# A change to a kernel

A Trainium2 kernel in Tile. Each change is traced through the code before it is run; then its result is given, and at the end why.

## The inputs

From the reference program:

~~~python
D_MODEL = 1024
BATCH = 1
SEQ = 1024
DEPTH = 2
N_MIXERS = 2
A_HEADS = 8
A_HEAD_DIM = 128
A_WIDTH = A_HEADS * A_HEAD_DIM
A_KV_LATENT = 256
IDX_HEADS = 8
IDX_DIM = 64
TOPK_MAX = 256
Q_BLOCK = 128
A_IN_COLS = A_WIDTH + A_KV_LATENT + IDX_HEADS * IDX_DIM + IDX_DIM + IDX_HEADS + A_WIDTH
B_HEADS = 4
B_WIDTH = 2 * D_MODEL
B_V_DIM = B_WIDTH // B_HEADS
B_QK_DIM = B_V_DIM // 2
B_QK_COLS = 2 * B_HEADS * B_QK_DIM
CONV_WIDTH = 4
CHUNK = 64
B_IN_COLS = B_QK_COLS + B_WIDTH + 2 * B_HEADS + B_WIDTH + B_WIDTH
N_A_LAYERS = (DEPTH + 1) // 2
N_B_LAYERS = DEPTH // 2
DEEPNORM_ALPHA = (2 * DEPTH) ** 0.25
DEEPNORM_BETA = (8 * DEPTH) ** -0.25
NORM_EPS = 1e-5
kernel_name = "dsa_mlstm_interleaved_deepnorm"
_drawn_inputs = setup_inputs
def setup_inputs(seed: int = 0) -> dict:
    key = jax.random.key(seed)
    ks = jax.random.split(key, 20)
    f32 = jnp.float32
    def nrm(k, shape, scale):
        return jax.random.normal(k, shape, f32) * scale
    nA, nB = N_A_LAYERS, N_B_LAYERS
    return {
        "x": nrm(ks[0], (BATCH, SEQ, D_MODEL), 1.0),
        "a_w_in": nrm(ks[1], (nA, D_MODEL, A_IN_COLS), D_MODEL ** -0.5),
        "a_kv_norm_g": 1.0 + nrm(ks[2], (nA, A_KV_LATENT), 0.02),
        "a_w_uk": nrm(ks[3], (nA, A_HEADS, A_HEAD_DIM, A_KV_LATENT), A_KV_LATENT ** -0.5),
        "a_w_uv": nrm(ks[4], (nA, A_HEADS, A_KV_LATENT, A_HEAD_DIM), A_KV_LATENT ** -0.5),
        "a_w_out": nrm(ks[5], (nA, A_WIDTH, D_MODEL), A_WIDTH ** -0.5 * DEEPNORM_BETA),
        "a_ln_g": 1.0 + nrm(ks[6], (nA, D_MODEL), 0.02),
        "a_ln_b": nrm(ks[7], (nA, D_MODEL), 0.02),
        "b_w_in": nrm(ks[8], (nB, D_MODEL, B_IN_COLS), D_MODEL ** -0.5),
        "b_i_bias": nrm(ks[9], (nB, B_HEADS), 0.1),
        "b_f_bias": jnp.linspace(3.0, 6.0, B_HEADS, dtype=f32)[None, :] + nrm(ks[10], (nB, B_HEADS), 0.1),
        "b_conv_w": nrm(ks[11], (nB, CONV_WIDTH, B_QK_COLS), CONV_WIDTH ** -0.5),
        "b_conv_b": nrm(ks[12], (nB, B_QK_COLS), 0.02),
        "b_head_norm_g": 1.0 + nrm(ks[13], (nB, B_HEADS, B_V_DIM), 0.02),
        "b_w_out": nrm(ks[14], (nB, B_WIDTH, D_MODEL), B_WIDTH ** -0.5 * DEEPNORM_BETA),
        "b_ln_g": 1.0 + nrm(ks[15], (nB, D_MODEL), 0.02),
        "b_ln_b": nrm(ks[16], (nB, D_MODEL), 0.02),
    }
def setup_inputs(seed=0):
    import zlib
    import numpy as np
    out = dict(_drawn_inputs(seed))
    spreads = {}
    factors = {'a_kv_norm_g': 8.0,
     'a_ln_g': 2.698,
     'b_i_bias': 200.0,
     'b_conv_b': 47.271,
     'b_head_norm_g': 85.546,
     'b_ln_g': 23.449,
     'b_ln_b': 23.425,
     'a_ln_b': 3.792}
    for name, (base, spread) in spreads.items():
        noise = np.random.default_rng([zlib.crc32(name.encode()), seed]).standard_normal(out[name].shape)
        drawn = base * np.exp(spread * noise) if base else spread * noise
        out[name] = __import__('jax').numpy.asarray(drawn.astype(out[name].dtype))
    for name, factor in factors.items():
        out[name] = (out[name] * factor).astype(out[name].dtype)
    return out
~~~

## The kernel

This version passes the check below. Parts that the changes do not touch are left out, as marked.

~~~python
from contextlib import ExitStack
import numpy as np
import concourse.bacc as bacc
import concourse.bass as bass
import concourse.tile as tile
from concourse import mybir
from concourse._compat import with_exitstack
from concourse.masks import make_identity
F32 = mybir.dt.float32
F32R = mybir.dt.float32r
BF16 = mybir.dt.bfloat16
I32 = mybir.dt.int32
AF = mybir.ActivationFunctionType
OP = mybir.AluOpType
T, D = 1024, 1024
NB = 8
# ... lines 17 to 21 left out
B_H, B_QK, B_V = 4, 256, 512
# ... lines 23 to 25 left out
def trunk(ctx, tc, I, out):
    nc = tc.nc
    PE, DVE, ACT, POOL, SP = nc.tensor, nc.vector, nc.scalar, nc.gpsimd, nc.sync
    consts = ctx.enter_context(tc.tile_pool(name="consts", bufs=1))
    dram = ctx.enter_context(tc.tile_pool(name="dram", bufs=1, space=bass.MemoryType.DRAM))
    ps = ctx.enter_context(tc.tile_pool(name="ps", bufs=1, space=bass.MemoryType.PSUM))
    xp = ctx.enter_context(tc.tile_pool(name="xp", bufs=16))
    wctx = ExitStack()
    wp = wctx.enter_context(tc.tile_pool(name="wp", bufs=3))
    def ps_a(name="pa"):
        return ps.tile([128, 512], F32, name=name, tag="a", bufs=4)
    def ps_y(name="py"):
        return ps.tile([128, 2, 512], F32, name=name, tag="y", bufs=2)
    def slab(name, dt=F32, shape=(128, 1024)):
        return xp.tile(list(shape), dt, name=name, tag="x", bufs=16)
    def f32(ap):
        return ap.bitcast(F32)
    def split_sb(src, h, l, eng=None):
        ACT.activation(h, src, AF.Copy)
        (eng or DVE).tensor_tensor(l, src, f32(h), op=OP.subtract)
    def mm3(o, sh, sl, mh, ml, start, stop):
        PE.matmul(o, lhsT=sh, rhs=mh, start=start, stop=False)
        PE.matmul(o, lhsT=sh, rhs=ml, start=False, stop=False)
        PE.matmul(o, lhsT=sl, rhs=mh, start=False, stop=stop)
    def load_w(src, shape, pool_l=False):
        st = wp.tile(list(shape), F32, name="w_st", tag="st", bufs=2)
# ... lines 52 to 57 left out
    ident = consts.tile([128, 128], F32, name="ident")
# ... lines 59 to 72 left out
    actx = ExitStack()
    ap_ = actx.enter_context(tc.tile_pool(name="ap", bufs=1))
# ... lines 75 to 87 left out
    for k in range(8):
        xs = ap_.tile([128, 1024], F32, name="xs", tag="p", bufs=4)
        st = wp.tile([128, 456], F32, name="w_st", tag="st", bufs=2)
        wh = wp.tile([128, 456], F32R, name="w_h", tag="wh", bufs=3)
        wl = wp.tile([128, 456], F32R, name="w_l", tag="wl", bufs=3)
# ... lines 93 to 108 left out
    def proj_T(src, pool_l=False):
        wh, wl = load_w(src, [128, 8, 128], pool_l)
# ... lines 111 to 157 left out
    def scores(b):
        n = 128 * (b + 1)
        nch = 1 if n <= 512 else 2
        w = n // nch
        for ch in range(nch):
            o = slice(ch * w, ch * w + w)
            for h in range(8):
                a = ps_a("sc")
                q = qs[h][:, b * 128:b * 128 + 128]
                PE.matmul(a[:, :w], lhsT=q, rhs=KH[:, o], start=True, stop=False)
                PE.matmul(a[:, :w], lhsT=q, rhs=KL[:, o], start=False, stop=True)
                if h % 2 == 0:
                    r2 = ap_.tile([128, 2, 512], F32, name="r", tag="z", bufs=2)
                r = r2[:, h % 2, :]
                ACT.activation(r[:, :w], a[:, :w], AF.Relu)
                if h == 0:
                    DVE.tensor_scalar(M[b][:, o], r[:, :w], wcol[:, b, h:h + 1], None, op0=OP.mult)
                else:
                    DVE.scalar_tensor_tensor(M[b][:, o], r[:, :w], wcol[:, b, h:h + 1], M[b][:, o],
                                             op0=OP.mult, op1=OP.add)
        POOL.affine_select(M[b][:, n - 128:n], M[b][:, n - 128:n], pattern=[[-1, 128]],
                           compare_op=OP.is_ge, fill=FILL, base=0, channel_multiplier=1)
# ... lines 180 to 220 left out
    def sel_final(g):
# ... lines 222 to 241 left out
        for i, b in enumerate(blocks):
            w = 128 * (b + 1)
            eq, pf = (wide()[:, :w] for _ in range(2))
# ... lines 245 to 253 left out
    def ckv_a():
        w = [load_w(I["w_ckv"][i], [128, 4, 256], True) for i in range(2)]
        for tp in range(4):
            if tp % 2 == 0:
                ckf.append(ap_.tile([128, 4, 256], F32, name="ckf", tag="z", bufs=2))
            a = ps_a("ck")
            for j in range(2):
                t = slice((2 * tp + j) * 128, (2 * tp + j) * 128 + 128)
                for k in range(8):
                    wh, wl = w[k // 4]
# ... lines 264 to 270 left out
    def ckv_b():
# ... lines 272 to 279 left out
        for tp in range(4):
# ... lines 281 to 286 left out
            for ct in range(2):
                src = at[:, ct * 256:ct * 256 + 256]
# ... lines 289 to 313 left out
    def v_piece(p, i):
        uh, ul = uw[p]
        half, sp = divmod(i, 2)
# ... lines 317 to 319 left out
        vh, vl = V[p][half]
# ... lines 321 to 334 left out
    def q_split(h, eng=POOL):
        qh, ql = slab("qh", F32R), slab("ql", F32R)
# ... lines 337 to 344 left out
    def soft(h, g):
        slope = 2.0 ** -(h + 1)
        qh, ql = qsp[h]
        kh, kl = kT[h]
        P = []
        for b in (2 * g, 2 * g + 1):
# ... lines 351 to 368 left out
            DVE.tensor_tensor_reduce(pv, y[:, :nch, :w],
                                     M[b][:].rearrange("p (a b) -> p a b", a=nch), -slope, 3e38,
                                     op0=OP.add, op1=OP.min, accum_out=mx[:])
            ACT.activation(p[:, :n], p[:, :n], AF.Exp, bias=mx[:, 0:1], scale=-1.0,
# ... lines 373 to 375 left out
            P.append(p)
        PR[h, g] = P
    def attend(h, g):
        P = PR.pop((h, g))
        o = ps_a("po")
        vt = V[h // 2]
        hd = slice((h % 2) * 128, (h % 2) * 128 + 128)
        for jp in range(g + 1):
            a = ps_a("pt")
            last = jp == g
            for j in range(2):
                for e in range(2):
                    if last and j == 1 and e == 0:
                        continue
                    s = (2 * jp + j) * 128
                    PE.transpose(a[:, j * 256 + e * 128:j * 256 + e * 128 + 128],
                                 P[e][:, s:s + 128], ident[:])
            th = ap_.tile([128, 512], F32R, name="pth", tag="th", bufs=4)
            tl = ap_.tile([128, 512], F32R, name="ptl", tag="tl", bufs=4)
            s = slice(0, 256 if last else 512)
            ACT.activation(th[:, s], a[:, s], AF.Copy)
            DVE.tensor_tensor(tl[:, s], a[:, s], f32(th[:, s]), op=OP.subtract)
            if last:
                pf = ap_.tile([128, 128], F32, name="pf", tag="pf", bufs=3)
                ACT.activation(pf[:], a[:, 384:512], AF.Copy)
            for j in range(1 if last else 2):
                st = 2 * jp + j
                vh, vl = (v[:, st % 4, hd] for v in vt[st // 4])
                js = slice(j * 256, j * 256 + 256)
                PE.matmul(o[:, :256], lhsT=vh, rhs=th[:, js], start=st == 0, stop=False)
                PE.matmul(o[:, :256], lhsT=vh, rhs=tl[:, js], start=False, stop=False)
                if last:
                    PE.matmul(o[:, 128:256], lhsT=Vf[h // 2][:, g, hd], rhs=pf[:], start=False, stop=False)
                PE.matmul(o[:, :256], lhsT=vl, rhs=th[:, js], start=False, stop=last)
        t = slice(g * 256, g * 256 + 256)
        DVE.tensor_tensor(og[h][:, t], o[:, :256], og[h][:, t], op=OP.mult)
    for i, b in enumerate((7, 4, 3, 6, 2, 5)):
        scores(b)
# ... lines 414 to 425 left out
    for g, (blocks, on_act) in groups.items():
# ... lines 427 to 435 left out
    steps = [(h, g) for h in range(8) for g in range(4)]
    extra = [[] for _ in steps]
    for h in range(1, 8):
        extra[4 * h - 3] += [lambda h=h: q_split(h), lambda h=h: z_load(h), lambda h=h: k_unit(h)]
    for p in range(1, 4):
        extra[8 * p - 5].append(lambda p=p: load_u(p))
        for i in range(4):
            extra[8 * p - 4 + i].append(lambda p=p, i=i: v_piece(p, i))
    soft(*steps[0])
    soft(*steps[1])
    for i, (h, g) in enumerate(steps):
        if i + 2 < len(steps):
            soft(*steps[i + 2])
        attend(h, g)
        for f in extra[i]:
            f()
    actx.close()
    x2ctx = ExitStack()
    x2p = x2ctx.enter_context(tc.tile_pool(name="x2p", bufs=16))
    lctx = ExitStack()
    lp = lctx.enter_context(tc.tile_pool(name="lp", bufs=1))
    lnA = consts.tile([128, 2, 8], F32, name="lnA")
    SP.dma_start(lnA[:], I["a_lnT"])
    W = []
    for k in range(8):
        st = wp.tile([128, 1024], F32, name="w_st", tag="st", bufs=2)
        SP.dma_start(st[:], I["a_w_out"][k])
        h, l = slab("woh", F32R), slab("wol", F32R)
# ... lines 464 to 471 stand in the diff
        for i in range(2):
            DVE.bn_stats(st[:, i, :], r[:, i * 512:i * 512 + 512])
        DVE.bn_aggr(mv[:], st[:].rearrange("p a b -> p (a b)"))
        DVE.tensor_scalar(mv[:, 1:2], mv[:, 1:2], EPS, None, op0=OP.add)
        rs = rsqrt(mv[:, 1:2], 1, pool, pre + "r")
        return mv, rs
    for b in range(NB):
        t = slice(b * 128, b * 128 + 128)
        xr = lp.tile([128, 1024], F32, name="xr", tag="xr", bufs=1)
        SP.dma_start(xr[:], I["x"][t, :])
        oh = wp.tile([128, 8, 128], F32R, name="oh", tag="wh", bufs=3)
        ol = wp.tile([128, 8, 128], F32R, name="ol", tag="wl", bufs=3)
        for h in range(8):
            split_sb(og[h][:, t], oh[:, h, :], ol[:, h, :], POOL)
        y = ps_y("yo")
        for h, hf in ([(h, hf) for h in range(8) for hf in range(2)] if b < 2 else
                      [(h, hf) for hf in range(2) for h in range(8)]):
                n = slice(hf * 512, hf * 512 + 512)
                mm3(y[:, hf, :], oh[:, h, :], ol[:, h, :], W[h][0][:, n], W[h][1][:, n], h == 0, h == 7)
        r = lp.tile([128, 1024], F32, name="r", tag="r", bufs=2)
        DVE.scalar_tensor_tensor(r[:], xr[:], ALPHA, y[:].rearrange("p a b -> p (a b)"),
                                 op0=OP.mult, op1=OP.add)
        mv, rs = ln_stats(r, lp, "la")
        DVE.tensor_scalar(r[:], r[:], mv[:, 0:1], rs[:, 0:1], op0=OP.subtract, op1=OP.mult)
        SP.dma_start(xh_dram[b], r[:])
        for c4 in range(2):
            a = ps_a("xt")
            for c in range(4):
                PE.transpose(a[:, c * 128:c * 128 + 128], r[:, (c4 * 4 + c) * 128:(c4 * 4 + c) * 128 + 128],
                             ident[:])
            for c in range(4):
# ... lines 503 to 512 stand in the diff
    vb = vctx.enter_context(tc.tile_pool(name="vb", bufs=1, side="right"))
    bp = bctx.enter_context(tc.tile_pool(name="bp", bufs=1, side="right"))
    X_dram = dram.tile([B_H, NB, 128, 2312], F32, name="X_dram")
    qk_dram = dram.tile([B_H, 128, 4, 1024], F32, name="qk_dram")
    G_dram = dram.tile([B_H, NB, 128, 4, 128], F32, name="G_dram")
    D_dram = dram.tile([B_H, 128, 1024], F32, name="D_dram")
    row_dram = dram.tile([2, B_H, 1024], F32, name="row_dram")
    r_dram = dram.tile([NB, 128, 1024], F32, name="r_dram")
    dec_dram = dram.tile([B_H, NB], F32, name="dec_dram")
    conv_w = consts.tile([128, 16, 4], F32, name="conv_w")
    SP.dma_start(conv_w[:], I["conv_w"])
    conv_b = consts.tile([128, 16], F32, name="conv_b")
    SP.dma_start(conv_b[:], I["conv_b"])
    hn_g = consts.tile([128, 16], F32, name="hn_g")
    SP.dma_start(hn_g[:], I["hn_g"])
    bias = consts.tile([36, 1], F32, name="bias")
    SP.dma_start(bias[:], I["if_bias"])
    one_zero = consts.tile([128, 4], F32, name="one_zero")
    POOL.memset(one_zero[:, 0:1], 1.0)
    POOL.memset(one_zero[:, 1:4], 0.0)
    acol = consts.tile([128, NB, B_H], F32, name="acol")
    emcol = consts.tile([128, NB, B_H], F32, name="emcol")
    wscol = consts.tile([128, NB, B_H], F32, name="wscol")
    dec = consts.tile([128, B_H, NB], F32, name="dec")
    GC, GV = [], []
    def gates():
        y = [ps_a("yg") for _ in range(2)]
        for c in range(NB):
            PE.transpose(y[c // 4][:36, (c % 4) * 128:(c % 4) * 128 + 128], GC[0][:, c, :], ident[:])
        li = bp.tile([4, 1024], F32, name="li", tag="li")
        small = consts.tile([4, 2 * NB], F32, name="small")
        for i in range(2):
            ACT.activation(li[:, i * 512:i * 512 + 512], y[i][0:4], AF.Identity, bias=bias[0:4, 0:1])
        R = [bp.tile([36, 1024], F32, name=f"f{i}", tag=f"f{i}") for i in range(5)]
        F = [r[32:36, :] for r in R]
        fx, e, u, d, zz = F
        for i in range(2):
            ACT.activation(fx[:, i * 512:i * 512 + 512], y[i][32:36], AF.Identity,
                           bias=bias[32:36, 0:1])
        ACT.activation(e, fx, AF.Abs)
        ACT.activation(e, e, AF.Exp, scale=-1.0)
        DVE.tensor_scalar(u, e, 1.0, None, op0=OP.add)
        DVE.tensor_scalar(d, u, 1.0, None, op0=OP.subtract)
        ACT.activation(u, u, AF.Ln)
        DVE.scalar_tensor_tensor(zz, d, 0.0, e, op0=OP.is_equal, op1=OP.mult)
        DVE.tensor_scalar(d, d, 1e-30, None, op0=OP.max)
        DVE.reciprocal(d, d)
        DVE.tensor_tensor(u, u, e, op=OP.mult)
        DVE.tensor_tensor(u, u, d, op=OP.mult)
        DVE.tensor_tensor(u, u, zz, op=OP.add)
        lf, m, b, A, keep = (r[0:4, :] for r in R)
        DVE.scalar_tensor_tensor(fx, fx, 0.0, u, op0=OP.min, op1=OP.subtract)
# ... lines 565 to 567 left out
        DVE.tensor_tensor_scan(m, lf, li[:], 0.0, op0=OP.add, op1=OP.max)
        DVE.tensor_tensor_scan(b, keep, lf, 0.0, op0=OP.mult, op1=OP.add)
        DVE.tensor_tensor(A, m, b, op=OP.subtract)
        DVE.tensor_tensor(li[:], li[:], b, op=OP.subtract)
# ... lines 572 to 575 left out
        DVE.tensor_tensor(g.rearrange("p (c t) -> p c t", c=NB), A.rearrange("p (c t) -> p c t", c=NB),
                          mprev[:, :, None].to_broadcast([4, NB, 128]), op=OP.subtract)
        ACT.activation(g, g, AF.Exp, scale=-1.0)
        ACT.activation(m, m, AF.Exp, scale=-1.0)
        dr = small[:, NB:2 * NB]
        DVE.tensor_copy(dr, g.rearrange("p (c t) -> p c t", c=NB)[:, :, 127])
        SP.dma_start(row_dram[0], A)
        SP.dma_start(row_dram[1], g)
        SP.dma_start(dec_dram[:], dr)
        GV.extend([li, m])
    def gate_cols():
        li, m = GV
        a = ps_a("gt")
        for i, src in enumerate((li, m)):
            for c in range(NB):
                PE.transpose(a[:, (i * 8 + c) * 4:(i * 8 + c) * 4 + 4], src[:, c * 128:c * 128 + 128],
                             ident[0:4, 0:4])
        DVE.tensor_copy(acol[:], a[:, 0:32].rearrange("p (c h) -> p c h", c=NB))
        DVE.tensor_copy(emcol[:], a[:, 32:64].rearrange("p (c h) -> p c h", c=NB))
    def gate_tables():
# ... lines 596 to 602 stand in the diff
            POOL.affine_select(Av, Av, pattern=[[0, NB], [1, 128]], compare_op=OP.is_ge, fill=BIG, base=0,
                               channel_multiplier=-1)
            for c in range(NB):
                ACT.activation(Av[:, c, :], Av[:, c, :], AF.Exp, scale=-1.0, bias=acol[:, c, h:h + 1])
# ... lines 607 to 629 stand in the diff
            POOL.memset(G[:, :, 4:32], 0.0)
        h, j0 = divmod(c0, 512)
# ... lines 632 to 647 stand in the diff
            DVE.tensor_tensor(vl[:, :, :, 0:256], yv, f32(vh[:, :, :, 0:256]), op=OP.subtract)
            for j in range(2):
                ACT.activation(vh[:, j, :, 256:258], oz, AF.Copy)
                ACT.activation(vl[:, j, :, 256:258], oz, AF.Copy, scale=0.0)
            for o, v in ((VO, vh), (VO + 516, vl)):
                o += 258 * j0
                SP.dma_start(X_dram[h][2 * tp:2 * tp + 2, :, o:o + 258 * nj].rearrange("b p n -> p b n"),
                             f32(v[:].rearrange("p b j n -> p b (j n)")))
            if nv < n:
                for i in range(2):
# ... lines 658 to 719 stand in the diff
            h, l = ((x[:] if e is None else x[:, e]) for x in g)
            for k in range(4):
                c = slice(k * 128, k * 128 + 128)
                mm3(o, h[:, c], l[:, c], *TT[right, k], k == 0, k == 3)
            return o
        def plus(self, u, p):
# ... lines 726 to 731 stand in the diff
            ACT.activation(self.u1[:], p, AF.Copy)
        def s2(self):
            self.out(0, 0, self.u1[:], self.product(ps_a("p2")[:], "A12", "B21"))
        def s6(self):
            self.u2 = self.plus(self.u1, self.product(ps_a("p6")[:], "S2", "T2"))
        def s5(self):
            self.y = ps_y("ys")
            self.product(self.y[:, 0], "S1", "T1")
        def s7(self):
            self.u3 = self.plus(self.u2, self.product(ps_a("p7")[:], "S3", "T3"))
            self.out(1, 1, self.u3[:], self.y[:, 0])
        def s4(self):
            self.out(1, 0, self.u3[:], self.product(ps_a("p4")[:], "A22", "T4"))
        def s3(self):
            u = self.u2[:]
            DVE.tensor_tensor(u, u, self.product(self.y[:, 1], "S4", "B22"), op=OP.add)
            self.out(0, 1, u, self.y[:, 0])
            self.post()
    def row_tile(name):
        return sp.tile([128, 1024], F32, name=name, tag="y", bufs=5)
    SG = {}
    def o_pair(h, i, n):
        t = SG[h, i] = []
        def out(r, c, a, p):
            if not t:
                t.extend([row_tile("sg"), row_tile("sg")])
            d = t[r][:, c * 512:c * 512 + 512]
            DVE.tensor_tensor(d, a, p, op=OP.add)
            ACT.activation(d, d, AF.Sigmoid)
        return Pair(I["w_o"], 4 * h + 2 * i, n, out, lambda: None)
    def z_pair(h, i, n):
        def out(r, c, a, p):
            t = SG[h, i]
            vt = 2 * i + r
            d = t[r][:, c * 512:c * 512 + 512]
            z = sa.tile([128, 512], F32, name="z", tag="z", bufs=1)
            DVE.tensor_tensor(z[:], a, p, op=OP.add)
            ACT.activation(z[:], z[:], AF.Silu)
            DVE.scalar_tensor_tensor(d, z[:], hn_g[:, 4 * h + vt:4 * h + vt + 1], d,
                                     op0=OP.mult, op1=OP.mult)
        def post():
            for r, t in enumerate(SG.pop((h, i))):
                SP.dma_start(G_dram[h][:, :, 2 * i + r, :].rearrange("c p t -> p c t"),
                             t[:].rearrange("p (c t) -> p c t", c=NB))
        return Pair(I["w_z1"], 4 * h + 2 * i, n, out, post)
    def qk_pair(h, i, n):
        t = []
        def out(r, c, a, p):
            if not t:
                t.extend([row_tile("yq"), row_tile("yq")])
            DVE.tensor_tensor(t[r][:, c * 512:c * 512 + 512], a, p, op=OP.add)
        def post():
            for r, y in enumerate(t):
                w = 4 * h + 2 * i + r
                acc = row_tile("acc")
                ACT.activation(acc[:], y[:], AF.Identity, scale=conv_w[:, w, 3:4], bias=conv_b[:, w:w + 1])
                for j in range(1, 4):
                    DVE.scalar_tensor_tensor(acc[:, j:], y[:, 0:1024 - j], conv_w[:, w, 3 - j:4 - j],
                                             acc[:, j:], op0=OP.mult, op1=OP.add)
# ... lines 791 to 903 stand in the diff
        DVE.tensor_scalar(t_[:], t_[:], ALPHA, None, op0=OP.mult)
# ... lines 905 to 911 stand in the diff
        num = ps_y("num")
        for j in range(2):
            mm3(num[:, j, :258], x[0], x[1], vh[:, j, :], vl[:, j, :], True, c == 0)
        if c:
            Cf, Ch, Cl = ST[h]
            for j in range(2):
                for i in range(2):
                    mm3(num[:, j, :258], x[2 + i], x[4 + i], Ch[:, i, j, :], Cl[:, i, j, :], False, i == 1)
        ACT.activation(hr[:, e, :, :], num[:, :, :258], AF.Copy)
        ACT.activation(num[:, :, :256], num[:, :, :256], AF.Square, accum_out=ss[:, e:e + 1])
    def m_update(h, c):
        x, vh, vl, G = IN[h, c]
        if c == NB - 1:
            return
        if c == 0:
            ST[h] = (mp.tile([128, 2, 2, 258], F32, name="Cf", tag="Cf", bufs=2),
                     mp.tile([128, 2, 2, 258], F32R, name="Ch", tag="Ch", bufs=2),
                     mp.tile([128, 2, 2, 258], F32R, name="Cl", tag="Cl", bufs=2))
        Cf, Ch, Cl = ST[h]
        dc = dec[:, h, c:c + 1]
        for i in range(2):
            u = ps_y("up")
            for j in range(2):
                mm3(u[:, j, :258], x[6 + i], x[8 + i], vh[:, j, :], vl[:, j, :], True, True)
            if c == 0:
                ACT.activation(Cf[:, i], u[:, :, :258], AF.Copy)
            else:
                DVE.scalar_tensor_tensor(Cf[:, i], Cf[:, i], dc, u[:, :, :258], op0=OP.mult, op1=OP.add)
            split_sb(Cf[:, i], Ch[:, i], Cl[:, i])
    def m_den(hp, c, hr, ss):
        den = mp.tile([128, 2], F32, name="den", tag="den", bufs=2)
# ... lines 943 to 946 left out
        DVE.tensor_tensor(den[:], den[:], ss[:], op=OP.add)
        DVE.tensor_scalar(den[:], den[:], 1.0 / B_V, None, op0=OP.mult)
        rs = rsqrt(den[:], 2, mp, "mr")
        for e in range(2):
            ACT.activation(hr[:, e, :, 0:256], hr[:, e, :, 0:256], AF.Copy, scale=rs[:, e:e + 1])
    def m_tail(h, c, hr):
        G = IN.pop((h, c))[3]
        e = h % 2
        at = ps_a("hT")
        for vt in range(4):
            PE.transpose(at[:, vt * 128:vt * 128 + 128],
                         hr[:, e, vt // 2, (vt % 2) * 128:(vt % 2) * 128 + 128], ident[:])
        hT = mp.tile([128, 512], F32, name="hT", tag="hT", bufs=1)
        DVE.tensor_tensor(hT[:], at[:], G[:], op=OP.mult)
        oh = mp.tile([128, 512], F32R, name="oh", tag="oh", bufs=2)
        ol = mp.tile([128, 512], F32R, name="ol", tag="ol", bufs=2)
        split_sb(hT[:], oh[:], ol[:])
        return oh, ol
    def out_mm(y, s, hp, O, ks):
        for k in ks:
            oh, ol = O[k // 4]
            c = slice((k % 4) * 128, (k % 4) * 128 + 128)
            w = W2[8 * hp + k]
            mm3(y[:, :s.stop - s.start], oh[:, c], ol[:, c], w[0][:, s], w[1][:, s], k == 0, k == 7)
    def rsqrt_act(x):
        y = mp.tile([128, 1], F32, name="fry", tag="fry", bufs=2)
        u = mp.tile([128, 1], F32, name="fru", tag="fru", bufs=2)
# ... lines 974 to 977 left out
        DVE.scalar_tensor_tensor(y[:], u[:], 1.5, y[:], op0=OP.add, op1=OP.mult)
        return y
    class Out:
        def __init__(self, hp, b, O):
            self.hp, self.b, self.O = hp, b, O
            cuts = (0, 512, 768, 1024) if hp and b == NB - 1 else (0, 512, 1024)
            self.parts = [slice(cuts[i], cuts[i + 1]) for i in range(len(cuts) - 1)]
            self.r = s4("r")
            SP.dma_start(self.r[:], (r_dram if hp else xh_dram)[b])
            if not hp:
                for t_, op in zip(lnt, (OP.mult, OP.add)):
                    DVE.tensor_tensor(self.r[:], self.r[:], t_[:], op=op)
            else:
                self.st = mp.tile([128, 4, 6], F32, name="fst", tag="fst", bufs=2)
            self.y = {}
        def mm(self, i, ks):
            if i not in self.y:
                self.y[i] = ps_a("yo")
            out_mm(self.y[i], self.parts[i], self.hp, self.O, ks)
            if ks[-1] == 7:
                s, r = self.parts[i], self.r
                DVE.tensor_tensor(r[:, s], r[:, s], self.y[i][:, :s.stop - s.start], op=OP.add)
                if self.hp:
                    for j in range(s.start // 256, s.stop // 256):
                        DVE.bn_stats(self.st[:, j, :], r[:, j * 256:j * 256 + 256])
# ... lines 1003 to 1018 left out
    steps = [(hp, c) for hp in range(2) for c in range(NB)]
    prev = None
    K8 = list(range(8))
    for s, (hp, c) in enumerate(steps):
# ... lines 1023 to 1033 left out
        if s + 1 < len(steps):
            hp1, c1 = steps[s + 1]
# ... lines 1036 to 1041 left out
        O = [m_tail(h, c, hr) for h in (A, Bh)]
# ... lines 1043 to 1096 left out
def kernel(**inputs):
    from concourse.bass_utils import run_bass_kernel_spmd
    nc = bacc.Bacc("TRN2", target_bir_lowering=False, num_devices=1)
    arrays, I = {}, {}
    for name, a in pack(inputs).items():
        arrays[f"in_{name}_dram"] = a
        I[name] = nc.dram_tensor(f"in_{name}_dram", a.shape, mybir.dt.from_np(a.dtype),
# ... lines 1104 to 1109 left out
~~~

## The check

Each version is built for the chip and then run in the instruction-level simulator with its race detector on. The run must end, and the outputs must be finite and agree with the reference within bounds. A version can fail by a data race, a semaphore race, a deadlock, NaN or inf, wrong values, a read of memory that it has not written, or a refusal by the build. The simulator fills memory that was never written with NaN and refuses most reads of bytes that still belong to an earlier tile. Tile gives a tile its slot at its first write; tiles of one tag take their slots in the order in which the code first writes them, while other ready work may be reordered; a deadlock over slots is found when the kernel is built.

## Change 1, to the kernel above

~~~diff
--- before.py
+++ after.py
@@ -464,8 +464,9 @@
         for n in (slice(0, 512), slice(512, 1024)):
             split_sb(st[:, n], h[:, n], l[:, n], POOL)
         W.append((h, l))
-    x1h = [x2p.tile([128, 1024], F32R, name="x1h", tag="x2", bufs=16) for _ in range(8)]
-    x1l = [x2p.tile([128, 1024], F32R, name="x1l", tag="x2", bufs=16) for _ in range(8)]
+    def x2half(name, dt=F32R):
+        return x2p.tile([128, 512], dt, name=name, tag="x2", bufs=32)
+    x1 = [[(x2half("x1h"), x2half("x1l")) for _ in range(2)] for _ in range(8)]
     def ln_stats(r, pool, pre):
         st = pool.tile([128, 2, 6], F32, name=pre + "st", tag=pre + "st", bufs=2)
         mv = pool.tile([128, 2], F32, name=pre + "mv", tag=pre + "mv", bufs=2)
@@ -503,10 +504,11 @@
                 k = c4 * 4 + c
                 s = a[:, c * 128:c * 128 + 128]
                 f = lp.tile([128, 128], F32, name="xf", tag="xf", bufs=2)
-                ACT.activation(x1h[k][:, t], s, AF.Identity, scale=lnA[:, 0, k:k + 1],
+                xh1, xl1 = (v[:, (b % 4) * 128:(b % 4) * 128 + 128] for v in x1[k][b // 4])
+                ACT.activation(xh1, s, AF.Identity, scale=lnA[:, 0, k:k + 1],
                                bias=lnA[:, 1, k:k + 1])
                 DVE.tensor_scalar(f[:], s, lnA[:, 0, k:k + 1], lnA[:, 1, k:k + 1], op0=OP.mult, op1=OP.add)
-                DVE.tensor_tensor(x1l[k][:, t], f[:], f32(x1h[k][:, t]), op=OP.subtract)
+                DVE.tensor_tensor(xl1, f[:], f32(xh1), op=OP.subtract)
     lctx.close()
     qctx.close()
     vctx, bctx = ExitStack(), ExitStack()
@@ -596,7 +598,7 @@
         SP.dma_start(dec[:].rearrange("p h c -> p (h c)"),
                      dec_dram[:].rearrange("h c -> (h c)").partition_broadcast(128))
         for h in range(B_H):
-            Ab = row_tile("Ab")
+            Ab = ci_tile("Ab", F32)
             SP.dma_start(Ab[:], row_dram[0, h].partition_broadcast(128))
             Av = Ab[:].rearrange("p (c t) -> p c t", c=NB)
             DVE.tensor_tensor(wscol[:, :, h], acol[:, :, h], Av[:, :, 127], op=OP.subtract)
@@ -607,23 +609,21 @@
             SP.dma_start(D_dram[h], Ab[:])
         ACT.activation(wscol[:], wscol[:], AF.Exp)
     VO = 1280
-    def v_unit(c0, c1, early, mid=None):
+    def v_unit(c0, c1, on_slabs):
         n = c1 - c0
         nv = min(c1, 2048) - c0
         w = []
-        for i in range(4):
-            st = wp.tile([128, 2, n], F32, name="v_st", tag="st", bufs=2)
-            SP.dma_start(st[:], I["w_vg"][:, 2 * i:2 * i + 2, c0:c1])
-            if i < 3:
-                wh = wp.tile([128, 2, n], F32R, name="v_h", tag="wh", bufs=3)
-                wl = wp.tile([128, 2, n], F32R, name="v_l", tag="wl", bufs=3)
-            elif early:
-                wh = vb.tile([128, 2, n], F32R, name="v_h", tag="h2")
-                wl = vb.tile([128, 2, n], F32R, name="v_l", tag="l2")
+        g = 1024 // n // 2 * 2 or 2
+        for i in range(8 // g):
+            st = wp.tile([128, g, n], F32, name="v_st", tag="st", bufs=2)
+            SP.dma_start(st[:], I["w_vg"][:, g * i:g * i + g, c0:c1])
+            if i < 3 and not on_slabs:
+                wh = wp.tile([128, g, n], F32R, name="v_h", tag="wh", bufs=3)
+                wl = wp.tile([128, g, n], F32R, name="v_l", tag="wl", bufs=3)
             else:
-                wh, wl = (slab("v_x", F32R, (128, 2, n)) for _ in range(2))
+                wh, wl = (slab("v_x", F32R, (128, g, n)) for _ in range(2))
             split_sb(st[:], wh[:], wl[:])
-            w += [(wh[:, j, :], wl[:, j, :]) for j in range(2)]
+            w += [(wh[:, j, :], wl[:, j, :]) for j in range(g)]
         if nv < n:
             G = bp.tile([128, NB, 36], F32, name="G", tag="G")
             GC.append(G)
@@ -632,16 +632,14 @@
         j0 //= 256
         nj = nv // 256
         for tp in range(4):
-            if mid and tp == 2:
-                mid()
             y = ps_y("yv")
             for j in range(2):
-                t = slice((2 * tp + j) * 128, (2 * tp + j) * 128 + 128)
+                t0 = ((2 * tp + j) % 4) * 128
                 for k in range(8):
-                    mm3(y[:, j, :n], x1h[k][:, t], x1l[k][:, t], *w[k], k == 0, k == 7)
-            pool, bufs = (vb, 1) if early else (ep, 1)
-            vh = pool.tile([128, 2, nj, 258], F32R, name="vh", tag="vh", bufs=bufs)
-            vl = pool.tile([128, 2, nj, 258], F32R, name="vl", tag="vl", bufs=bufs)
+                    xh1, xl1 = (v[:, t0:t0 + 128] for v in x1[k][tp // 2])
+                    mm3(y[:, j, :n], xh1, xl1, *w[k], k == 0, k == 7)
+            vh = vb.tile([128, 2, nj, 258], F32R, name="vh", tag="vh", bufs=1)
+            vl = vb.tile([128, 2, nj, 258], F32R, name="vl", tag="vl", bufs=1)
             yv = y[:, :, :nv].rearrange("p b (j n) -> p b j n", j=nj)
             oz = one_zero[:, 0:4].rearrange("p (j n) -> p j n", j=2)[:, j0:j0 + nj]
             ACT.activation(vh[:, :, :, 0:256], yv, AF.Copy)
@@ -658,62 +656,58 @@
                     DVE.tensor_copy(G[:, 2 * tp:2 * tp + 2, 32 * i:32 * i + 4],
                                     y[:, :, 256 + 4 * i:260 + 4 * i])
     TT = {}
-    def right_factors():
-        for j in range(4):
-            b1 = bp.tile([128, 1024], F32, name="b1", tag="f0")
-            b2 = bp.tile([128, 1024], F32, name="b2", tag="f1")
-            for b_, k in ((b1, j), (b2, 4 + j)):
-                DVE.tensor_tensor(b_[:], f32(x1h[k][:]), f32(x1l[k][:]), op=OP.add)
-            t1, t2 = slice(0, 512), slice(512, 1024)
-            f = bp.tile([128, 2, 512], F32, name="tf", tag="tf")
-            DVE.tensor_tensor(f[:, 0], b1[:, t2], b1[:, t1], op=OP.subtract)
-            DVE.tensor_tensor(f[:, 1], b2[:, t2], f[:, 0], op=OP.subtract)
-            T1 = slab("T1", F32R, (128, 2, 512)), slab("T1", F32R, (128, 2, 512))
-            split_sb(f[:], T1[0][:], T1[1][:])
-            DVE.tensor_tensor(b1[:, t2], b2[:, t2], b1[:, t2], op=OP.subtract)
-            DVE.tensor_tensor(b1[:, t1], b2[:, t1], f[:, 1], op=OP.subtract)
-            T2 = slab("T2", F32R, (128, 2, 512)), slab("T2", F32R, (128, 2, 512))
-            split_sb(b1[:].rearrange("p (a b) -> p a b", a=2), T2[0][:], T2[1][:])
-            TT["T1", j] = (T1[0][:, 0], T1[1][:, 0])
-            TT["T2", j] = (T1[0][:, 1], T1[1][:, 1])
-            TT["T3", j] = (T2[0][:, 1], T2[1][:, 1])
-            TT["T4", j] = (T2[0][:, 0], T2[1][:, 0])
-            TT["B11", j] = (x1h[j][:, t1], x1l[j][:, t1])
-            TT["B21", j] = (x1h[4 + j][:, t1], x1l[4 + j][:, t1])
-            TT["B22", j] = (x1h[4 + j][:, t2], x1l[4 + j][:, t2])
+    def right_factors(j):
+        b1 = bp.tile([128, 2, 512], F32, name="b1", tag="b1")
+        b2 = bp.tile([128, 2, 512], F32, name="b2", tag="b2")
+        for b_, k in ((b1, j), (b2, 4 + j)):
+            for i in range(2):
+                h, l = x1[k][i]
+                DVE.tensor_tensor(b_[:, i], f32(h[:]), f32(l[:]), op=OP.add)
+        f = bp.tile([128, 2, 512], F32, name="tf", tag="tf")
+        DVE.tensor_tensor(f[:, 0], b1[:, 1], b1[:, 0], op=OP.subtract)
+        DVE.tensor_tensor(f[:, 1], b2[:, 1], f[:, 0], op=OP.subtract)
+        T1 = slab("T1", F32R, (128, 2, 512)), slab("T1", F32R, (128, 2, 512))
+        split_sb(f[:], T1[0][:], T1[1][:])
+        DVE.tensor_tensor(b1[:, 1], b2[:, 1], b1[:, 1], op=OP.subtract)
+        DVE.tensor_tensor(b1[:, 0], b2[:, 0], f[:, 1], op=OP.subtract)
+        T2 = slab("T2", F32R, (128, 2, 512)), slab("T2", F32R, (128, 2, 512))
+        split_sb(b1[:], T2[0][:], T2[1][:])
+        TT["T1", j] = (T1[0][:, 0], T1[1][:, 0])
+        TT["T2", j] = (T1[0][:, 1], T1[1][:, 1])
+        TT["T3", j] = (T2[0][:, 1], T2[1][:, 1])
+        TT["T4", j] = (T2[0][:, 0], T2[1][:, 0])
+        for n, (k, i) in {"B11": (j, 0), "B21": (4 + j, 0), "B22": (4 + j, 1)}.items():
+            TT[n, j] = tuple(v[:] for v in x1[k][i])
     class Pair:
         def __init__(self, src, i, n, out, post):
             self.src, self.i, self.n, self.out, self.post = src, i, n, out, post
         def prep0(self):
             S = [128, 2, 512]
-            if self.n % 2:
-                s1, s2 = (sa.tile(S, F32, name="p_st", tag="st2", bufs=2) for _ in range(2))
-            else:
-                s1, s2 = (wp.tile(S, F32, name="p_st", tag="st", bufs=2) for _ in range(2))
+            s1, s2 = (wp.tile(S, F32, name="p_st", tag="st", bufs=2) for _ in range(2))
             for s, i in ((s1, self.i), (s2, self.i + 1)):
                 SP.dma_start(s[:].rearrange("p a b -> p (a b)"), self.src[i].rearrange("p k c -> p (k c)"))
             self.s, self.L = (s1, s2), {}
-            self.group(s1, "A11", "A12")
+            self.group(s1[:], "A11", "A12")
         def group(self, src, a, b):
             S = [128, 2, 512]
             g = (wp.tile(S, F32R, name="p_h", tag="wh", bufs=3),
                  wp.tile(S, F32R, name="p_l", tag="wl", bufs=3))
-            split_sb(src[:], g[0][:], g[1][:])
+            split_sb(src, g[0][:], g[1][:])
             self.L[a], self.L[b] = (g, 0), (g, 1)
         def prep1(self):
             s1, s2 = self.s
-            f = sa.tile([128, 2, 512], F32, name="p_f", tag="pf")
+            f = self.f = sa.tile([128, 3, 512], F32, name="p_f", tag="pf")
             DVE.tensor_tensor(f[:, 1], s2[:, 0], s2[:, 1], op=OP.add)
             DVE.tensor_tensor(f[:, 0], f[:, 1], s1[:, 0], op=OP.subtract)
-            self.group(f, "S2", "S1")
+            self.group(f[:, 0:2], "S2", "S1")
             DVE.tensor_tensor(s2[:, 0], s1[:, 0], s2[:, 0], op=OP.subtract)
-            DVE.tensor_tensor(s1[:, 1], s1[:, 1], f[:, 0], op=OP.subtract)
+            DVE.tensor_tensor(f[:, 2], s1[:, 1], f[:, 0], op=OP.subtract)
         def prep2(self):
-            self.group(self.s[1], "S3", "A22")
+            self.group(self.s[1][:], "S3", "A22")
         def prep3(self):
             g3 = (sa.tile([128, 512], F32R, name="p_h3", tag="h3"),
                   sa.tile([128, 512], F32R, name="p_l3", tag="l3"))
-            split_sb(self.s[0][:, 1], g3[0][:], g3[1][:])
+            split_sb(self.f[:, 2], g3[0][:], g3[1][:])
             self.L["S4"] = (g3, None)
         def product(self, o, left, right):
             g, e = self.L[left]
@@ -726,6 +720,18 @@
             t = sa.tile([128, 512], F32, name="u", tag="u", bufs=3)
             DVE.tensor_tensor(t[:], u[:], p, op=OP.add)
             return t
+        def last(self):
+            p6 = self.product(ps_a("p6")[:], "S2", "T2")
+            self.s5()
+            p7 = self.product(ps_a("p7")[:], "S3", "T3")
+            p4 = self.product(ps_a("p4")[:], "A22", "T4")
+            self.s1()
+            self.u2 = self.plus(self.u1, p6)
+            self.u3 = self.plus(self.u2, p7)
+            self.out(1, 1, self.u3[:], self.y[:, 0])
+            self.out(1, 0, self.u3[:], p4)
+            self.s2()
+            self.s3()
         def s1(self):
             p = self.product(ps_a("p1")[:], "A11", "B11")
             self.u1 = sa.tile([128, 512], F32, name="u", tag="u", bufs=3)
@@ -791,113 +797,139 @@
                 ACT.activation(acc[:], acc[:], AF.Silu)
                 SP.dma_start(qk_dram[h][:, 2 * i + r, :], acc[:])
         return Pair(I["w_qk"], 4 * h + 2 * i, n, out, post)
-    def chunk_inputs(h):
-        qk = [slab("qk") for _ in range(4)]
-        for i in (2, 3, 0, 1):
-            SP.dma_start(qk[i][:], qk_dram[h][:, i, :])
-        Dt, gb = slab("Dt"), slab("gb")
-        SP.dma_start(Dt[:], D_dram[h])
-        SP.dma_start(gb[:], row_dram[1, h].partition_broadcast(128))
-        def put(o, n, c0, nc_, t):
-            SP.dma_start(X_dram[h][c0:c0 + nc_, :, o:o + n].rearrange("c p t -> p c t"),
+    class ChunkInputs:
+        def __init__(self, h, g):
+            self.h, self.g = h, g
+        def load(self):
+            h, o = self.h, slice(self.g * 512, self.g * 512 + 512)
+            self.qk = [x2half("ci", F32) for _ in range(4)]
+            self.Dt, self.gb = x2half("Dt", F32), x2half("gb", F32)
+            for i in (2, 3, 0, 1):
+                SP.dma_start(self.qk[i][:], qk_dram[h][:, i, o])
+            SP.dma_start(self.Dt[:], D_dram[h][:, o])
+            SP.dma_start(self.gb[:], row_dram[1, h, o].partition_broadcast(128))
+        def put(self, o, n, c0, nc_, t):
+            SP.dma_start(X_dram[self.h][c0:c0 + nc_, :, o:o + n].rearrange("c p t -> p c t"),
                          f32(t).rearrange("p (c t) -> p c t", c=nc_))
-        for g in range(2):
+        def scores(self):
+            qk, c0 = self.qk, 4 * self.g
             a = ps_a("ms")
             for c in range(4):
-                t = slice((4 * g + c) * 128, (4 * g + c) * 128 + 128)
                 s = slice(c * 128, c * 128 + 128)
-                PE.matmul(a[:, s], lhsT=qk[2][:, t], rhs=qk[0][:, t], start=True, stop=False)
-                PE.matmul(a[:, s], lhsT=qk[3][:, t], rhs=qk[1][:, t], start=False, stop=True)
-            p = slab("p", F32, (128, 512))
-            DVE.scalar_tensor_tensor(p[:], a[:], 1.0 / 16, Dt[:, g * 512:g * 512 + 512],
-                                     op0=OP.mult, op1=OP.mult)
-            pp = slab("pp", F32R, (128, 1024))
-            split_sb(p[:], pp[:, 0:512], pp[:, 512:1024])
-            put(0, 128, 4 * g, 4, pp[:, 0:512])
-            put(128, 128, 4 * g, 4, pp[:, 512:1024])
-        for g in range(4):
+                PE.matmul(a[:, s], lhsT=qk[2][:, s], rhs=qk[0][:, s], start=True, stop=False)
+                PE.matmul(a[:, s], lhsT=qk[3][:, s], rhs=qk[1][:, s], start=False, stop=True)
+            p = self.Dt
+            DVE.scalar_tensor_tensor(p[:], a[:], 1.0 / 16, p[:], op0=OP.mult, op1=OP.mult)
+            ph, pl = x2half("cph"), x2half("cpl")
+            split_sb(p[:], ph[:], pl[:])
+            self.put(0, 128, c0, 4, ph[:])
+            self.put(128, 128, c0, 4, pl[:])
+            for i in range(2):
+                DVE.scalar_tensor_tensor(qk[i][:], qk[i][:], 1.0 / 16, self.gb[:], op0=OP.mult, op1=OP.mult)
+                q = ci_tile("qhl", F32R)
+                split_sb(qk[i][:], q[:, 0:512], q[:, 512:1024])
+                self.put(256 + 128 * i, 128, c0, 4, q[:, 0:512])
+                self.put(512 + 128 * i, 128, c0, 4, q[:, 512:1024])
+        def keys(self, g):
             kt = ps_a("kt")
+            c0 = 4 * self.g + 2 * g
             for c in range(2):
                 t = slice((2 * g + c) * 128, (2 * g + c) * 128 + 128)
                 for i in range(2):
-                    PE.transpose(kt[:, c * 256 + i * 128:c * 256 + i * 128 + 128], qk[2 + i][:, t], ident[:])
-            kk = slab("kk", F32R, (128, 1024))
+                    PE.transpose(kt[:, c * 256 + i * 128:c * 256 + i * 128 + 128], self.qk[2 + i][:, t],
+                                 ident[:])
+            kk = ci_tile("kk", F32R)
             for c in range(2):
-                w = wscol[:, 2 * g + c, h:h + 1]
+                w = wscol[:, c0 + c, self.h:self.h + 1]
                 s, hs, ls = (slice(o + c * 256, o + c * 256 + 256) for o in (0, 0, 512))
                 ACT.activation(kk[:, hs], kt[:, s], AF.Copy, scale=w)
                 DVE.scalar_tensor_tensor(kk[:, ls], kt[:, s], w, f32(kk[:, hs]), op0=OP.mult, op1=OP.subtract)
-            put(768, 256, 2 * g, 2, kk[:, 0:512])
-            put(1024, 256, 2 * g, 2, kk[:, 512:1024])
-        for i in range(2):
-            DVE.scalar_tensor_tensor(qk[i][:], qk[i][:], 1.0 / 16, gb[:], op0=OP.mult, op1=OP.mult)
-            qh, ql = slab("qh", F32R), slab("ql", F32R)
-            split_sb(qk[i][:], qh[:], ql[:])
-            put(256 + 128 * i, 128, 0, 8, qh[:])
-            put(512 + 128 * i, 128, 0, 8, ql[:])
+            self.put(768, 256, c0, 2, kk[:, 0:512])
+            self.put(1024, 256, c0, 2, kk[:, 512:1024])
     def load_w2(k, st, h, l):
         SP.dma_start(st[:], I["b_w_out"][k])
         split_sb(st[:], h[:], l[:])
         return h, l
     W2 = {}
+    v_unit(1792, 2056, False)
+    gates()
+    gate_cols()
+    right_factors(0)
+    v_unit(0, 512, True)
+    right_factors(1)
+    v_unit(512, 1024, False)
+    right_factors(2)
+    v_unit(1024, 1536, True)
+    right_factors(3)
+    v_unit(1536, 1792, False)
+    bctx.close()
+    actx, sctx = ExitStack(), ExitStack()
+    sa = actx.enter_context(tc.tile_pool(name="sa", bufs=1))
+    vctx.close()
+    sp = sctx.enter_context(tc.tile_pool(name="sp", bufs=1, side="right"))
+    def ci_tile(name, dt):
+        return sp.tile([128, 1024], dt, name=name, tag="ci", bufs=2)
     order = ctx.enter_context(ExitStack())
     order.enter_context(tc.manual_schedule(engines={PE.engine}))
-    v_unit(1792, 2056, True)
-    gates()
-    right_factors()
-    v_unit(0, 512, True)
-    actx, sctx = ExitStack(), ExitStack()
-    def mid():
-        nonlocal sa
-        gate_cols()
-        bctx.close()
-        sa = actx.enter_context(tc.tile_pool(name="sa", bufs=1))
-    sa = None
-    v_unit(512, 1024, True, mid)
-    vctx.close()
-    sp = sctx.enter_context(tc.tile_pool(name="sp", bufs=1, side="right"))
     pairs = []
-    for h in range(B_H):
-        for i in range(2):
-            for f in (qk_pair, o_pair, z_pair):
-                pairs.append(f(h, i, len(pairs)))
+    for fs in ((qk_pair,), (o_pair, z_pair)):
+        for h in range(B_H):
+            for i in range(2):
+                for f in fs:
+                    pairs.append(f(h, i, len(pairs)))
+    units = {9 + 3 * u // 2: ChunkInputs(u // 2, u % 2) for u in range(8)}
     p = pairs[0]
     for f in (p.prep0, p.prep1, p.prep2, p.prep3, p.s1, p.s2):
         f()
-    for n, p in enumerate(pairs):
-        q = pairs[n + 1] if n + 1 < len(pairs) else None
-        steps = [p.s6, p.s5, p.s7, p.s4, p.s3]
-        if q:
-            steps = [q.prep0, p.s6, p.s5, q.prep1, p.s7, q.s1, p.s4, q.prep2, q.s2, p.s3, q.prep3]
-        for f in steps:
-            f()
-            if n == 4 and f == p.s7:
-                gate_tables()
+    for n, p in enumerate(pairs[:-1]):
+        q = pairs[n + 1]
+        u = units.get(n)
+        if n + 1 in units:
+            units[n + 1].load()
+        q.prep0()
+        p.s6()
+        p.s5()
+        q.prep1()
+        p.s7()
+        if n == 3:
+            gate_tables()
+        if u:
+            u.scores()
+        if q != pairs[-1]:
+            q.s1()
+        if u:
+            u.keys(0)
+        p.s4()
+        q.prep2()
+        if q != pairs[-1]:
+            q.s2()
+        if u:
+            u.keys(1)
+        p.s3()
+        q.prep3()
+    pairs[-1].last()
+    for k in range(8):
+        W2[k] = load_w2(k, row_tile("w2_st"), slab("wo2", F32R), slab("wo2", F32R))
+    actx.close()
+    x2ctx.close()
+    wctx.close()
+    mp = ctx.enter_context(tc.tile_pool(name="mp", bufs=1))
     sctx.close()
-    actx.close()
     ep = ctx.enter_context(tc.tile_pool(name="ep", bufs=1, side="right"))
-    chunk_inputs(0)
-    v_unit(1024, 1536, False)
-    chunk_inputs(1)
-    v_unit(1536, 1792, False)
-    chunk_inputs(2)
-    chunk_inputs(3)
-    for k in range(8):
-        W2[k] = load_w2(k, wp.tile([128, 1024], F32, name="w2_st", tag="st", bufs=2),
-                        slab("wo2", F32R), slab("wo2", F32R))
     ST, IN = {}, {}
     def m_load(h, c):
-        X = ep.tile([128, VO + 1032], F32R, name="X", tag="X", bufs=3)
-        SP.dma_start(f32(X[:]), X_dram[h, c])
+        X = mp.tile([128, VO + 1032], F32R, name="X", tag="X", bufs=3)
+        if c:
+            SP.dma_start(f32(X[:]), X_dram[h, c])
+        else:
+            for o in (slice(768, VO + 1032), slice(0, 256)):
+                SP.dma_start(f32(X[:, o]), X_dram[h, c][:, o])
         G = ep.tile([128, 512], F32, name="sG", tag="sG", bufs=4)
         SP.dma_start(G[:], G_dram[h, c].rearrange("p v t -> p (v t)"))
         v = X[:, VO:].rearrange("p (a j n) -> p a j n", a=2, j=2)
         IN[h, c] = ([X[:, i * 128:i * 128 + 128] for i in range(10)], v[:, 0], v[:, 1], G)
     for h in range(2):
         m_load(h, 0)
-    x2ctx.close()
-    wctx.close()
-    mp = ctx.enter_context(tc.tile_pool(name="mp", bufs=1))
     lnt = [mp.tile([128, 1024], F32, name=n, tag=n) for n in ("ga", "ba")]
     for t_, n in zip(lnt, ("a_ln_g", "a_ln_b")):
         SP.dma_start(t_[:], I[n].partition_broadcast(128))
@@ -905,7 +937,7 @@
     def s4(name):
         return mp.tile([128, 1024], F32, name=name, tag="s4", bufs=3)
     def w2m():
-        return mp.tile([128, 1024], F32R, name="wo2", tag="w2", bufs=8)
+        return ep.tile([128, 1024], F32R, name="wo2", tag="w2", bufs=8)
     def m_num(h, c, hr, ss):
         x, vh, vl, G = IN[h, c]
         e = h % 2
~~~

### Trace

1. The diff, hunk by hunk.
   - x1h/x1l (16 tiles of 4 KiB) become `x2half`, tag "x2", bufs=32, 2 KiB each, held in `x1[k][half]`.
   - The layernorm writers use `x1[k][b // 4]` at column `(b % 4) * 128`.
   - `Ab` moves from tag "y" to `ci_tile` (pool sp, tag "ci", bufs=2).
   - `v_unit` gets `g` and `on_slabs`. Weight splits go to wp "wh"/"wl" (3 each) or to tag "x" (16 slots). vb "h2"/"l2" are gone and vh/vl always come from vb.
   - `right_factors(j)` runs once per j, with b1/b2/tf in bp and four slabs.
   - `Pair`: staging always in wp "st", `f` of three rows in "pf", and a new `last`.
   - `chunk_inputs` becomes `ChunkInputs` on "x2" and "ci".
   - Order of the v units, pool opening and closing, and the start of the manual schedule are rearranged. X moves to mp and the W2 tiles of `w2m` to ep.

2. x1 indexing. The 8 x 2 x 2 = 32 halves meet bufs=32 exactly. For b=0 the write is x1[k][0] columns 0:128; b=3 gives 384:512; b=4 gives x1[k][1] columns 0:128; b=7 gives 384:512. In `v_unit`, tp=0 reads half 0 at t0=0 and 128, tp=1 at 256 and 384. For tp=2, `(4 % 4) * 128` is 0 in half `2 // 2` = 1, and tp=3, j=1 gives 384. Writers and readers agree.

3. `g = 1024 // n // 2 * 2 or 2`. For n=264: 3, then 1, then 2, so four trips. For n=512: g=2, four trips. For n=256: g=4, two trips. Each slab holds g*n*4 bytes, at most 4096. The list `w` reaches eight entries each time. Shapes close.

4. `right_factors(j)` algebra. Write B11, B12 for the halves of b1 and B21, B22 for those of b2. f0 = B12 - B11; f1 = B22 - f0; then b1[1] = B22 - B12 and b1[0] = B21 - f1. The old code had the same with t1/t2 slices. T3 is T2[:,1] and T4 is T2[:,0], as before. B11, B21 and B22 are x1[j][0], x1[4+j][0] and x1[4+j][1], which matches.

5. Slots of tag "x". `slab` is `xp.tile(..., tag="x", bufs=16)`. The earlier W tiles (16) are last read by the out-projection matmuls, so they drain. Does the new interleaving fit in 16?
   - `v_unit(1792, 2056, False)`: i=3 takes 2 slabs, which end with that unit.
   - `right_factors(0)`: T1 is two slabs and T2 two more, so 4. Their readers are the `product` calls of every pair, down to the last, so they stay held.
   - `v_unit(0, 512, True)`: `if i < 3 and not on_slabs` is false on all four trips, so 4 x 2 = 8 slabs. Live: 4 + 8 = 12. It fits.
   - `right_factors(1)`: 8 held. `v_unit(512, 1024, False)`: 2 slabs, 10 live.
   - `right_factors(2)`: 12 held.
   - `v_unit(1024, 1536, True)`: again 8 slabs. 12 + 8 = 20 against 16.

6. Can the third of those v_x pairs still find a slot? Four slots are free at most, taken by i=0 and i=1. The i=2 pair waits for `split_sb(st[:], wh[:], wl[:])` to get a slot. Which tiles could leave?
   - The i=0 pair is read by `mm3(..., *w[k], ...)` with k=0,1 in every tp, the last being tp=3.
   - tp=2 needs a `ps_y` slot, and tag "y" has bufs=2, so it needs tp=0's y back. That y is read by the vh copy only after k=7, which reads the i=3 pair, itself without a slot.
   So reordering of matmuls gives no way out: i=2 waits for i=0's release, and i=0's release waits for i=3.

7. Can a factor slab leave instead? `for k in range(4): ... *TT[right, k]` in each product sums over k=0..3, so every pair needs T1..T4 of j=3. Those come from `right_factors(3)`, first written after the v_x tiles in the order of the tag. The T tiles of j=0..2 are also read by later pairs, down to `pairs[-1].last()`. No factor slab can be freed before the blocked one is written. The cycle closes on both sides.

8. Was this present before the change? Before it, the 16 factor slabs came first and the early units took wp for i<3 and vb "h2"/"l2" for i=3, so no slab was requested on top of the 16. The v_x units with `early=False` ran after the pairs. The count of 20 is new.

9. Remaining places. `v_unit(1536, 1792, False)` runs with 16 factor slabs held, but has two trips, both in wp, so it asks for no slab. `bctx` closes before `vctx`, in stack order on the right side; `ci_tile` is defined before `gate_tables` is called at n=3. `GC[0]` is filled by the first unit before `gates()`.

10. Space in the pair phase, per partition: xp 65536, x2 65536, wp 32768 (8 + 12 + 12 KiB), sa 6144 + 4096 + 6144 + 2048 = 18432, sp 20480 + 8192 = 28672. The sum is 210944. The Trainium skill gives about 208 KiB usable, leaving about 1,900 for consts. Printed consts come to roughly 1600 bytes with 32-byte padding; others lie in left-out lines. The old v phase held 163840 + 16448 + 29824 = 210112, so this phase is 832 bytes larger than a peak that fitted. A refusal for space is possible but not shown.

11. Pairs. `last` calls s5 before s3, and s1 before it reads u1. Its three held products p6, p7 and p4 plus p1 use four "a" banks, equal to bufs=4; p6 is freed by `plus`, p7 next and p4 by `out`, before s2 asks for another. y is one of two. In `prep1`, `f[:, 2]` is written before `prep3` reads it. In `units`, u=0 gives 9, u=7 gives 19, below 23, and each `load` comes one step ahead. By n=8 all x1 halves other than B11/B21/B22 (24 halves live) have ended: 8 free against 6 loads plus cph and cpl, 8. It fits.

12. Weighing. The tag "x" demand of 20 live tiles against 16 slots in `v_unit(1024, 1536, True)` is certain on every schedule and meets a closed wait cycle, which is found when slots are assigned at build. The space sum of step 10 is only possible and unproven. The forecast is a deadlock over slots.

Verdict before the run: it deadlocks (chance of passing: 4 in 100).

### Result

The version deadlocked.

~~~text
DeadlockException: Deadlock detected!
Tile v_x_7486 (needed by I-7488, InstActivation from kernel.py::44) is waiting for a slot of tag 'x' of pool 'xp' (bufs=16); all of that tag's slots are held by T1_6904, T1_6905, T1_7183, T1_7184, T1_7462, T1_7463, T2_6910, T2_6911, T2_7189, T2_7190, T2_7468, T2_7469, v_x_7474, v_x_7475, v_x_7480, v_x_7481.
Tile v_st_7751 (needed by I-7752, InstDMACopy from kernel.py::619) is waiting for a slot of tag 'st' of pool 'wp' (bufs=2); all of that tag's slots are held by v_st_7484, v_st_7490.
Tile yv_7614 (needed by I-7615, InstMatmult from kernel.py::47) is waiting for a slot of tag 'y' of pool 'ps' (bufs=2); all of that tag's slots are held by yv_7496, yv_7555.
If the tiles on a line above must be live at the same time, raise bufs= for their tag or give some of them another tag.
  line 1138, in kernel: with tile.TileContext(nc, schedule_with_timeline_sim=True) as tc:
~~~

## Trying a fix

Steps 5 to 7 found this: the twelve T1 and T2 tiles of `right_factors(0)` to `right_factors(2)` plus v_x_7474, 7475, 7480 and 7481 fill 16 slots, so v_x_7486, the third pair's first tile, waits. The repair must start `v_unit(1024, 1536, True)` with eight factors held.

~~~diff
--- before.py
+++ after.py
@@ -859,6 +859,6 @@
     right_factors(1)
     v_unit(512, 1024, False)
+    v_unit(1024, 1536, True)
     right_factors(2)
-    v_unit(1024, 1536, True)
     right_factors(3)
     v_unit(1536, 1792, False)
~~~

With `right_factors(0)` and `right_factors(1)` holding 8 slabs, the unit's 8 v_x tiles make exactly 16, and its own matmuls free them before `right_factors(2)` and `right_factors(3)` refill the tag. No pool grows. Hidden risks are the 210944-byte pair phase and tag x2 at n=9, where unit 10 loads before unit 9's `scores`; independent reads there should still release enough halves. A pass is likely. Chance of passing: 77 in 100.

The patched version passed the check.

The run confirms the cause, and the build now passes; the patched version was not run on a chip. The patch cures the fault: only two factor sets, eight slabs, stand beside the unit's eight weights. It gives up the change's alternation of factor calls and v units there. The "must" before the patch is too strong: passing `False` to that unit would also bring the count down, to 12 + 2, untested. No run varied the loads at n=9 alone.

## Why change 1 failed

The rule that decides the case is the build message's: a tile waits while all slots of its tag are held. Such a wait is harmless when the holders can end without the waiting tile. Here they cannot, since the weights need their own unit to finish and the factors serve all later pairs. Before the change, no early unit took slabs beside the factors: they used wp and vb.

On a chip. The build stops while the instructions are being ordered, so no program exists and nothing reaches a chip.

The trace in hindsight. Both forecasts were right. Steps 5 to 7 decided the first. Step 11 is false in "8 free against 6 loads plus cph and cpl, 8": `units` has 9 and 10, so at n=9 `units[n + 1].load()` asks for six more before the first unit's `scores`, 14 tiles in all. It relies on releases: the two loads ask for 12 tiles, four more than are free, and the first unit's four qk tiles and gb need no cph to end. Those five cover the four and leave one slot for cph; cpl then needs a slot from the second unit's qk or gb tiles, which need neither cph nor cpl to end. The patched version keeps those lines and passes. Step 8 is loose in "the 16 factor slabs came first": the old `v_unit(1792, 2056, True)` ran before them, but it took no slab, so the conclusion stands. Step 10 gives 210944, 832 more than the old v phase, and rested partly on left-out consts. The patched version keeps the same pools, so that space doubt closes.

To carry over. When a change interleaves short-lived tiles with long-lived ones on one tag, add up the live tiles at each call in written order, and check for each tile that must wait whether some holder can end without that tile.
